# A change to a kernel

A Trainium2 kernel in Tile for eight cores. Each change is traced through the code before it is run; then its result is given, and at the end why.

## The inputs

From the reference program:

~~~python
D_MODEL = 2048
BATCH = 1
SEQ = 512
DEPTH = 2
NORM_EPS = 1e-6
BLOCK = 128
LRU_WIDTH = 1024
LRU_BLOCKS = 8
LRU_BLOCK_DIM = LRU_WIDTH // LRU_BLOCKS
CONV_WIDTH = 4
LRU_C = 8.0
SWA_Q_HEADS = 16
SWA_KV_HEADS = 2
SWA_HEAD_DIM = 64
SWA_GROUP = SWA_Q_HEADS // SWA_KV_HEADS
SWA_WIDTH = SWA_Q_HEADS * SWA_HEAD_DIM
SWA_KV_WIDTH = SWA_KV_HEADS * SWA_HEAD_DIM
WINDOW = 128
EVEN_SPLITS = [LRU_WIDTH, LRU_WIDTH, SWA_WIDTH, SWA_KV_WIDTH, SWA_KV_WIDTH, SWA_WIDTH]
EVEN_IN = sum(EVEN_SPLITS)
EVEN_MIX = LRU_WIDTH + SWA_WIDTH
MLA_HEADS = 8
MLA_Q_RANK = 768
MLA_KV_RANK = 512
MLA_NOPE = 128
MLA_ROPE = 64
MLA_V = 128
MLA_WIDTH = MLA_HEADS * MLA_V
ROPE_THETA = 10000.0
DIFF_HEADS = 8
DIFF_QK = 64
DIFF_V = 2 * DIFF_QK
DIFF_QK_WIDTH = DIFF_HEADS * 2 * DIFF_QK
DIFF_WIDTH = DIFF_HEADS * DIFF_V
DIFF_LAYER_IDX = 1
DIFF_LAMBDA_INIT = 0.8 - 0.6 * math.exp(-0.3 * DIFF_LAYER_IDX)
ODD_IN = sum(ODD_SPLITS)
ODD_MIX = MLA_WIDTH + DIFF_WIDTH
~~~

The reference program's inputs, by name, type and shape, before any split over the cores:

~~~text
x: bfloat16 [1, 512, 2048]
norm_gains: bfloat16 [2, 2048]
final_norm_gain: bfloat16 [2048]
l0_w_in: bfloat16 [2048, 4352]
l0_conv_w: bfloat16 [4, 1024]
l0_conv_b: bfloat16 [1024]
l0_gate_x_w: bfloat16 [8, 128, 128]
l0_gate_x_b: bfloat16 [8, 128]
l0_gate_a_w: bfloat16 [8, 128, 128]
l0_gate_a_b: bfloat16 [8, 128]
l0_lru_lambda: bfloat16 [1024]
l0_sinks: bfloat16 [16]
l0_w_out: bfloat16 [2048, 2048]
l1_w_in: bfloat16 [2048, 6464]
l1_q_norm: bfloat16 [768]
l1_w_uq: bfloat16 [768, 1536]
l1_kv_norm: bfloat16 [512]
l1_w_ukv: bfloat16 [512, 2048]
l1_lambda_q1: bfloat16 [64]
l1_lambda_k1: bfloat16 [64]
l1_lambda_q2: bfloat16 [64]
l1_lambda_k2: bfloat16 [64]
l1_subln: bfloat16 [128]
l1_w_out: bfloat16 [2048, 2048]
~~~

## The kernel

This version passes the check below.

~~~python
import math
import ml_dtypes
import numpy as np
import concourse.bass as bass
from concourse import mybir
AL = mybir.AluOpType
AF = mybir.ActivationFunctionType
AX = mybir.AxisListType
BF = mybir.dt.bfloat16
F16 = mybir.dt.float16
F32 = mybir.dt.float32
I32 = mybir.dt.int32
ALLC = ("core_a", "core_b", "hbm")
LAMBDA_INIT = 0.8 - 0.6 * math.exp(-0.3)
NEG = -1e9
def input_shard_spec():
    return {
        "final_norm_gain": (ALLC,),
        "l0_conv_w": (None, ALLC),
        "l0_conv_b": (ALLC,),
        "l0_gate_x_w": (ALLC, None, None),
        "l0_gate_x_b": (ALLC, None),
        "l0_gate_a_w": (ALLC, None, None),
        "l0_gate_a_b": (ALLC, None),
        "l0_lru_lambda": (ALLC,),
        "l0_sinks": (ALLC,),
        "l0_w_out": (None, ALLC),
        "l1_q_norm": (ALLC,),
        "l1_w_uq": (None, ALLC),
        "l1_kv_norm": (ALLC,),
        "l1_w_ukv": (None, ALLC),
        "l1_w_out": (None, ALLC),
    }
def _consts():
    bf = ml_dtypes.bfloat16
    i = np.arange(128)
    eye = np.eye(128, dtype=np.float32)
    prev = np.where(i[None, :] > i[:, None], 0.0, NEG)
    cur = np.where(i[None, :] <= i[:, None], 0.0, NEG)
    cb = np.concatenate([eye, prev, cur], 1).astype(bf)
    s = np.arange(512, dtype=np.float32)
    freq = (np.float32(10000.0) ** (-np.arange(32, dtype=np.float32) / np.float32(32))).astype(np.float32)
    ang = (freq[:, None] * s[None, :]).astype(np.float32)
    cos, sin = np.cos(ang), np.sin(ang)
    csq = np.concatenate([cos, cos, -sin, sin], 0).astype(np.float32)
    tk = np.zeros((96, 1024), np.float32)
    sel = np.zeros((96, 258), np.float32)
    for r in range(8):
        for p in range(8):
            d = 8 * r + p
            row = 12 * r + p
            tk[row, :512] = cos[d % 32]
            tk[row, 512:] = sin[d % 32]
            for half in (0, 64):
                sel[row, half + d] = 1.0
                if d < 32:
                    sel[row, 128 + half + d + 32] = 1.0
                else:
                    sel[row, 128 + half + d - 32] = -1.0
        sel[12 * r + 8, 256] = sel[12 * r + 9, 256] = 1.0
        sel[12 * r + 10, 257] = sel[12 * r + 11, 257] = 1.0
    return cb, csq, tk, sel.astype(np.float16)
def kernel(tc, ins, outs):
    nc = tc.nc
    out = outs[0]
    cb_np, csq_np, tk_np, sel_np = _consts()
    cb_d = nc.inline_tensor(cb_np, name="cb_d")
    csq_d = nc.inline_tensor(csq_np, name="csq_d")
    tk_d = nc.inline_tensor(tk_np, name="tk_d")
    sel_d = nc.inline_tensor(sel_np, name="sel_d")
    pid = nc.sync.partition_id()
    pidg = pid // 4
    groups = [list(range(8))]
    with tc.sbuf_pool(name="sb", bufs=1) as sb, tc.psum_pool(name="ps", bufs=1) as ps:
        def TB(shape, dt, name):
            return sb.tile(shape, dt, name=name)
        p0c = tc.sbuf_pool(name="p0", bufs=1)
        p0 = p0c.__enter__()
        def T0(shape, dt, name):
            return p0.tile(shape, dt, name=name)
        def PA(name, dt=F32):
            return ps.tile([128, 512], dt, name=name, tag="A", bufs=4)
        def PS(name, dt=F32):
            return ps.tile([128, 512 if dt == F32 else 1024], dt, name=name, tag="S", bufs=2)
        def PT(name, dt=F32):
            return ps.tile([128, 512 if dt == F32 else 1024], dt, name=name, tag="T", bufs=2)
        x_d = ins["x"][0].rearrange("(t p) d -> p t d", p=128)
        w0 = ins["l0_w_in"][:].rearrange("(k p) c -> p k c", p=128)
        w1 = ins["l1_w_in"][:].rearrange("(k p) c -> p k c", p=128)
        prm = TB([32, 128], BF, "prm")
        nc.vector.memset(prm[:], 0.0)
        cb = TB([128, 384], BF, "cb")
        nc.scalar.dma_start(cb[:], cb_d[:])
        nc.scalar.dma_start(prm[0:16, :], ins["norm_gains"][0].rearrange("(r c) -> r c", c=128))
        identb = cb[:, 0:128]
        xn = T0([128, 4, 2048], BF, "xn")
        wx = T0([128, 16, 128], BF, "wx")
        wq = T0([128, 16, 128], BF, "wq")
        wkv = T0([128, 16, 128], BF, "wkv")
        def ldx(j):
            nc.sync.dma_start(xn[:, :, 256 * j:256 * j + 256], x_d[:, :, 256 * j:256 * j + 256])
        for j in range(4):
            ldx(j)
        nc.sync.dma_start(wx[:, 0:8, :], w0[:, 0:8, bass.ds(pid * 128, 128)])
        for j in range(4, 8):
            ldx(j)
        nc.sync.dma_start(wx[:, 8:16, :], w0[:, 8:16, bass.ds(pid * 128, 128)])
        nc.sync.dma_start(wkv[:, :, 0:64], w0[:, :, bass.ds(pidg * 64 + 3072, 64)])
        nc.sync.dma_start(wkv[:, :, 64:128], w0[:, :, bass.ds(pidg * 64 + 3200, 64)])
        nc.sync.dma_start(wq[:], w0[:, :, bass.ds(pid * 128 + 2048, 128)])
        nc.gpsimd.dma_start(prm[16:20, :], ins["l0_conv_w"][:])
        nc.gpsimd.dma_start(prm[20:21, :], ins["l0_conv_b"][None, :])
        nc.gpsimd.dma_start(prm[21:22, :], ins["l0_gate_x_b"][:])
        nc.gpsimd.dma_start(prm[22:23, :], ins["l0_gate_a_b"][:])
        nc.gpsimd.dma_start(prm[23:24, :], ins["l0_lru_lambda"][None, :])
        nc.gpsimd.dma_start(prm[24:25, :], ins["l1_subln"][None, :])
        wgx = TB([128, 128], BF, "wgx")
        wga = TB([128, 128], BF, "wga")
        nc.gpsimd.dma_start(wgx[:], ins["l0_gate_x_w"][0])
        nc.gpsimd.dma_start(wga[:], ins["l0_gate_a_w"][0])
        rows = TB([1, 1024], BF, "rows")
        nc.gpsimd.dma_start(rows[0:1, 160:162], ins["l0_sinks"][None, :])
        wlg = T0([128, 16, 128], BF, "wlg")
        nc.sync.dma_start(wlg[:], w0[:, :, bass.ds(pid * 128 + 1024, 128)])
        wsg = T0([128, 16, 128], BF, "wsg")
        nc.sync.dma_start(wsg[:], w0[:, :, bass.ds(pid * 128 + 3328, 128)])
        nc.sync.dma_start(rows[0:1, 0:96], ins["l1_q_norm"][None, :])
        nc.sync.dma_start(rows[0:1, 96:160], ins["l1_kv_norm"][None, :])
        nc.sync.dma_start(rows[0:1, 256:512], ins["final_norm_gain"][None, :])
        for i, n in enumerate(("l1_lambda_q1", "l1_lambda_k1", "l1_lambda_q2", "l1_lambda_k2")):
            nc.sync.dma_start(rows[0:1, 512 + 64 * i:576 + 64 * i], ins[n][None, :])
        xo = T0([128, 4, 256], BF, "xo")
        nc.sync.dma_start(xo[:], x_d[:, :, bass.ds(pid * 256, 256)])
        g1r = TB([2, 128], BF, "g1r")
        nc.sync.dma_start(g1r[:], ins["norm_gains"][1].rearrange("(r c) -> r c", c=128)[bass.ds(pid * 2, 2), :])
        wo0 = T0([128, 16, 256], BF, "wo0")
        nc.sync.dma_start(wo0[:], ins["l0_w_out"][:].rearrange("(k p) c -> p k c", p=128))
        wlat = TB([128, 16, 168], BF, "wlat")
        nc.sync.dma_start(wlat[:, :, 0:96], w1[:, :, bass.ds(pid * 96, 96)])
        nc.sync.dma_start(wlat[:, :, 96:160], w1[:, :, bass.ds(pid * 64 + 768, 64)])
        nc.sync.dma_start(wlat[:, :, 160:168], w1[:, :, bass.ds(pid * 8 + 1280, 8)])
        wl1 = {n: sb.tile([128, 16, 128], BF, name="w_" + n) for n in ("dq", "dk", "dv", "mg", "dg")}
        wl1_off = {"dq": 2368, "dk": 3392, "dv": 4416, "mg": 1344, "dg": 5440}
        wuq = TB([128, 6, 256], BF, "wuq")
        wukv = TB([128, 4, 256], BF, "wukv")
        wo1 = TB([128, 16, 256], BF, "wo1")
        sel = TB([96, 258], F16, "sel")
        def gated(dst, src, after):
            if after is not None:
                idx = tuple([slice(0, 1)] + [0] * (len(dst.shape) - 2) + [slice(0, 1)])
                nc.gpsimd.tensor_copy(dst[idx], after)
            nc.sync.dma_start(dst, src)
        def load_w1(n, after):
            gated(wl1[n][:], w1[:, :, bass.ds(pid * 128 + wl1_off[n], 128)], after)
        load_w1("dq", None)
        load_w1("dk", None)
        ya_all = TB([128, 8, 512], F16, "ya_all")
        yb_all = TB([128, 8, 512], F16, "yb_all")
        hxf = [TB([128, 4128], F16, "hx0"), TB([128, 4128], F16, "hx1")]
        hx = [h[:, 0:4096].rearrange("p (r f) -> p r f", r=8) for h in hxf]
        ssq_all = TB([8, 512], F32, "ssq_all")
        gq = TB([128, 6, 512], F16, "gq")
        gkv = TB([128, 4, 512], F16, "gkv")
        g3 = TB([96, 512], F16, "g3")
        yd_all = ya_all
        rcv = [hxf[t // 2][:, 2064 * (t % 2):2064 * (t % 2) + 2064].bitcast(F32).rearrange("p (r f) -> p r f", r=8) for t in range(4)]
        identh = TB([128, 128], F16, "identh")
        onesf = TB([128, 128], F32, "onesf")
        onesb = TB([128, 128], BF, "onesb")
        p1_box = []
        def newton(v, n, name, scale, eps):
            vv = sb.tile([128, n], F32, name=name + "_v")
            nc.vector.tensor_scalar(vv[:], v, scale, eps, op0=AL.mult, op1=AL.add)
            y = sb.tile([128, n], F32, name=name + "_y")
            nc.vector.tensor_scalar(y[:].bitcast(I32), vv[:].bitcast(I32), -0.5, 1597463007.0, op0=AL.mult, op1=AL.add)
            a = sb.tile([128, n], F32, name=name + "_a")
            for _ in range(2):
                nc.vector.scalar_tensor_tensor(a[:], y[:], -0.5, y[:], op0=AL.mult, op1=AL.mult)
                nc.vector.tensor_tensor(a[:], a[:], vv[:], op=AL.mult)
                nc.vector.scalar_tensor_tensor(y[:], a[:], 1.5, y[:], op0=AL.add, op1=AL.mult)
            return y, vv
        def bcast_cols(col, name):
            hl = sb.tile([128, 2, 4], BF, name=name + "_hl")
            nc.vector.tensor_copy(hl[:, 0, :], col)
            nc.vector.tensor_tensor(hl[:, 1, :], col, hl[:, 0, :], op=AL.subtract)
            p = PT(name + "_p")
            for t in range(4):
                for e in range(2):
                    nc.tensor.matmul(p[:, 128 * t:128 * t + 128], lhsT=hl[:, e, t:t + 1].to_broadcast([128, 128]), rhs=identb, start=(e == 0), stop=(e == 1))
            r = (p1_box[0] if p1_box else sb).tile([128, 512], F32, name=name)
            nc.scalar.copy(r[:], p[:])
            return r
        with tc.manual_schedule(engines={mybir.EngineType.PE}), tc.collective(
            replica_groups=groups,
            shared_outs=[t[:] for t in (ya_all, yb_all, hxf[0], hxf[1], ssq_all, gq, gkv, g3)],
            sems=17,
        ) as cc:
            sems = iter(cc.sems)
            def allgather(dst, src, pattern, **sizes):
                s = next(sems)
                inc = cc.remote_dma_broadcast_einops(dst, src, remote_sem=s, repeat=pattern, sizes=sizes or None)
                cc.wait_inc(s, inc, acquire=[dst])
            queue = []
            def push(cost, fn):
                queue.append((cost, fn))
            def fill(n):
                while queue and (n > 0 or queue[0][0] == 0):
                    c, fn = queue.pop(0)
                    fn()
                    n -= c
            def drain():
                fill(10 ** 6)
            def mm_t(dst, w, kt, rhs, st, sp):
                nc.tensor.matmul(dst[:], lhsT=w[:, kt, :], rhs=rhs, start=st, stop=sp)
            epsc = TB([128, 1], F32, "epsc")
            nc.vector.memset(epsc[:], 1e-6)
            nc.vector.memset(onesf[:], 1.0)
            nc.vector.memset(onesb[:], 1.0)
            nc.vector.tensor_copy(identh[:], identb)
            g0p = PT("g0p", BF)
            nc.tensor.transpose(g0p[:, 0:16], prm[0:16, :], identb[0:16, 0:16])
            g0c = TB([128, 16], F32, "g0c")
            nc.vector.tensor_copy(g0c[:], g0p[:, 0:16])
            hT = T0([128, 16, 512], BF, "hT")
            pzx = PA("pzx")
            ssq0 = TB([128, 4, 3], F32, "ssq0")
            sqj = T0([128, 1024], BF, "sqj")
            sqv = T0([128, 1024], BF, "sqv")
            def xtr(j):
                tp = PS("tp", BF)
                for m in range(2):
                    for t in range(4):
                        c0 = 256 * j + 128 * m
                        nc.tensor.transpose(tp[:, 512 * m + 128 * t:512 * m + 128 * t + 128], xn[:, t, c0:c0 + 128], identb)
                for m in range(2):
                    kt = 2 * j + m
                    nc.vector.tensor_scalar(hT[:, kt, :], tp[:, 512 * m:512 * m + 512], g0c[:, kt:kt + 1], None, op0=AL.mult)
                if j in (3, 5, 7):
                    c0, c1 = {3: (0, 1024), 5: (1024, 1536), 7: (1536, 2048)}[j]
                    for t in range(4):
                        if j != 5 and t == 3:
                            nc.vector.tensor_tensor_reduce(out=sqv[:, 0:c1 - c0], in0=xn[:, t, c0:c1], in1=xn[:, t, c0:c1], scale=1.0, scalar=0.0,
                                                           op0=AL.mult, op1=AL.add, accum_out=ssq0[:, t, j // 2 - 1:j // 2])
                        else:
                            nc.scalar.activation(sqj[:, 0:c1 - c0], xn[:, t, c0:c1], AF.Square, accum_out=ssq0[:, t, j // 2 - 1:j // 2])
            def zx(kt):
                mm_t(pzx, wx, kt, hT[:, kt, :], kt == 0, kt == 15)
            for j in range(4):
                xtr(j)
            kz = T0([128, 2, 512], F16, "kz")
            nc.gpsimd.memset(kz[:], 0.0)
            vz = T0([128, 4, 2, 128], F16, "vz")
            nc.gpsimd.memset(vz[:], 0.0)
            xin = T0([128, 516], F16, "xin")
            nc.gpsimd.memset(xin[:, 0:3], 0.0)
            for kt in range(4):
                zx(kt)
            xtr(4)
            for kt in range(4, 8):
                zx(kt)
            prp = PT("prp", BF)
            nc.tensor.transpose(prp[:, 0:32], prm[:], identb[0:32, 0:32])
            prc = TB([128, 40], F32, "prc")
            nc.vector.tensor_copy(prc[:, 0:32], prp[:, 0:32])
            nc.vector.tensor_scalar(prc[:, 34:36], prc[:, 21:23], 0.5, None, op0=AL.mult)
            sp4 = TB([128, 2], F32, "sp4")
            nc.scalar.activation(sp4[:, 0:1], prc[:, 23:24], AF.Softplus, scale=-1.0)
            nc.scalar.activation(sqj[:, 0:1], sp4[:, 0:1], AF.Sqrt)
            nc.vector.tensor_scalar(sp4[:, 1:2], sp4[:, 0:1], -4.0, None, op0=AL.mult)
            nc.vector.tensor_scalar(sp4[:, 0:1], sp4[:, 0:1], 4.0, None, op0=AL.mult)
            subl = TB([128, 1], F32, "subl")
            nc.vector.tensor_scalar(subl[:], prc[:, 24:25], 0.5 * (1.0 - LAMBDA_INIT), None, op0=AL.mult)
            cdg = T0([128, 4, 128], BF, "cdg")
            for i in range(4):
                nc.gpsimd.tensor_scalar(cdg[:, i, :], identb, prc[:, 16 + i:17 + i], None, op0=AL.mult)
            for j in range(5, 8):
                xtr(j)
            bcp = PT("bcp")
            nc.tensor.matmul(bcp[:, 160:162], lhsT=onesb[0:1, :], rhs=rows[0:1, 160:162], start=True, stop=True)
            gbc = TB([128, 512], F32, "gbc")
            nc.vector.tensor_copy(gbc[:, 160:162], bcp[:, 160:162])
            sink = gbc[:, 160:162]
            nsink = TB([128, 2], F32, "nsink")
            nc.vector.tensor_scalar(nsink[:], sink, -1.0, None, op0=AL.mult)
            for kt in range(8, 16):
                zx(kt)
            ss0 = TB([128, 4], F32, "ss0")
            nc.vector.tensor_reduce(ss0[:], ssq0[:], axis=AX.X, op=AL.add)
            inv0 = TB([128, 4], F32, "inv0")
            nc.scalar.activation(inv0[:], ss0[:], AF.Sqrt, bias=epsc[:, 0:1], scale=1.0 / 2048)
            r0 = TB([128, 4], F32, "r0")
            nc.vector.reciprocal(r0[:], inv0[:])
            pzkv, pzq = PA("pzkv"), PA("pzq")
            for t in range(4):
                for k4 in range(4):
                    def f(t=t, k4=k4):
                        for kt in range(4 * k4, 4 * k4 + 4):
                            nc.tensor.matmul(pzkv[:, 128 * t:128 * t + 128], lhsT=hT[:, kt, 128 * t:128 * t + 128], rhs=wkv[:, kt, :], start=(kt == 0), stop=(kt == 15))
                    push(1, f)
            kk = T0([128, 4, 128], F16, "kk")
            def kv_out():
                zkv = pzkv[:].rearrange("p (t c) -> p t c", t=4)
                r0b = r0[:].unsqueeze(2).to_broadcast([128, 4, 64])
                nc.vector.tensor_tensor(kk[:, :, 0:64], zkv[:, :, 0:64], r0b, op=AL.mult)
                nc.vector.tensor_tensor(vz[:, :, 0, 0:64], zkv[:, :, 64:128], r0b, op=AL.mult)
                nc.gpsimd.tensor_copy(kk[:, :, 64:128], kk[:, :, 0:64])
                nc.gpsimd.tensor_copy(vz[:, :, 1, 64:128], vz[:, :, 0, 0:64])
            push(0, kv_out)
            def k_tr():
                ktp = PT("ktp", F16)
                for t in range(4):
                    nc.tensor.transpose(ktp[:, 128 * t:128 * t + 128], kk[:, t, :], identh[:])
                nc.scalar.copy(kz[0:64, 0, :], ktp[0:64, 0:512])
                nc.vector.tensor_copy(kz[64:128, 1, :], ktp[64:128, 0:512])
            fill(7)
            rb0 = bcast_cols(r0[:], "rb0")
            nc.vector.tensor_tensor(xin[:, 3:515], pzx[:], rb0[:], op=AL.mult)
            nc.scalar.activation(sqj[:, 0:1], rb0[:, 0:1], AF.Tanh)
            qT = T0([128, 512], F16, "qT")
            for kt in range(16):
                push(1, lambda kt=kt: mm_t(pzq, wq, kt, hT[:, kt, :], kt == 0, kt == 15))
                if kt == 5:
                    push(1, k_tr)
            push(0, lambda: nc.vector.scalar_tensor_tensor(qT[:], pzq[:], 0.125, rb0[:], op0=AL.mult, op1=AL.mult))
            fill(7)
            pcv = PT("pcv")
            for i in range(4):
                nc.tensor.matmul(pcv[:], lhsT=cdg[:, i, :], rhs=xin[:, i:i + 512], start=(i == 0), stop=(i == 3))
            xc = T0([128, 512], F16, "xc")
            nc.scalar.activation(xc[:], pcv[:], AF.Identity, bias=prc[:, 20:21])
            fill(5)
            pgi, pgr = PA("pgi"), PA("pgr")
            nc.tensor.matmul(pgr[:], lhsT=wga[:], rhs=xc[:], start=True, stop=True)
            nc.tensor.matmul(pgi[:], lhsT=wgx[:], rhs=xc[:], start=True, stop=True)
            ti = T0([128, 512], F32, "ti")
            tr = T0([128, 512], F32, "tr")
            nc.scalar.activation(tr[:], pgr[:], AF.Tanh, bias=prc[:, 35:36], scale=0.5)
            la = T0([128, 512], F32, "la")
            lt = T0([128, 512], F32, "lt")
            nc.scalar.activation(la[:], tr[:], AF.Exp, bias=sp4[:, 1:2], scale=sp4[:, 1:2])
            nc.scalar.activation(lt[:], tr[:], AF.Tanh, bias=sp4[:, 0:1], scale=sp4[:, 0:1])
            nc.scalar.activation(ti[:], pgi[:], AF.Tanh, bias=prc[:, 34:35], scale=0.5)
            a2 = T0([128, 512], F32, "a2")
            nc.gpsimd.tensor_tensor(a2[:], la[:], la[:], op=AL.mult)
            nc.vector.scalar_tensor_tensor(a2[:], a2[:], 1.0, lt[:], op0=AL.add, op1=AL.mult)
            nc.scalar.activation(a2[:], a2[:], AF.Sqrt, scale=0.25)
            uu = T0([128, 512], F32, "uu")
            nc.vector.scalar_tensor_tensor(uu[:], ti[:], 1.0, xc[:], op0=AL.add, op1=AL.mult)
            nc.vector.tensor_tensor(uu[:], uu[:], a2[:], op=AL.mult)
            hh = T0([128, 512], F32, "hh")
            nc.vector.tensor_tensor_scan(hh[:], la[:], uu[:], 0.0, op0=AL.mult, op1=AL.add)
            drain()
            pzl, pzs = PA("pzl"), PA("pzs")
            gl, tl = T0([128, 512], F32, "gl"), T0([128, 512], F32, "tl")
            ya = T0([128, 512], F16, "ya")
            for kt in range(16):
                push(1, lambda kt=kt: mm_t(pzl, wlg, kt, hT[:, kt, :], kt == 0, kt == 15))
            def ya_out():
                nc.vector.tensor_tensor(gl[:], pzl[:], rb0[:], op=AL.mult)
                nc.scalar.activation(tl[:], gl[:], AF.Tanh, scale=0.5)
                nc.vector.scalar_tensor_tensor(gl[:], tl[:], 1.0, gl[:], op0=AL.add, op1=AL.mult)
                nc.vector.scalar_tensor_tensor(ya[:], hh[:], 0.5, gl[:], op0=AL.mult, op1=AL.mult)
                allgather(ya_all[:], ya[:], "R p f -> S p R f")
            push(0, ya_out)
            for kt in range(16):
                push(1, lambda kt=kt: mm_t(pzs, wsg, kt, hT[:, kt, :], kt == 0, kt == 15))
            gs, ts_ = lt, tr
            def gs_out():
                nc.vector.tensor_tensor(gs[:], pzs[:], rb0[:], op=AL.mult)
                nc.scalar.activation(ts_[:], gs[:], AF.Tanh, scale=0.5)
                nc.vector.scalar_tensor_tensor(gs[:], ts_[:], 1.0, gs[:], op0=AL.add, op1=AL.mult)
            push(0, gs_out)
            pw = T0([128, 4, 2, 256], F16, "pw")
            pwT = T0([128, 4, 4, 128], F16, "pwT")
            st4 = TB([128, 4, 12], F32, "st4")
            def swa_sc(n):
                sc = PS("sc")
                lo = 0 if n else 128
                for h in range(2):
                    nc.tensor.matmul(sc[:, 256 * h + lo:256 * h + 256], lhsT=identb, rhs=cb[:, 128 + lo:384], start=True, stop=False)
                    nc.tensor.matmul(sc[:, 256 * h + lo:256 * h + 256], lhsT=qT[:, 128 * n:128 * n + 128],
                                     rhs=kz[:, h, 128 * n - 128 + lo:128 * n + 128], start=False, stop=True)
                sv = sc[:].rearrange("p (h k) -> p h k", h=2)[:, :, lo:256]
                nm, es, den = st4[:, n, 0:2], st4[:, n, 2:4], st4[:, n, 4:6]
                nc.vector.tensor_reduce(nm, sv, axis=AX.X, op=AL.max, negate=True)
                nc.vector.tensor_tensor(nm, nm, nsink[:], op=AL.min)
                nc.vector.tensor_tensor(es, nm, sink, op=AL.add)
                for h in range(2):
                    nc.scalar.activation(pw[:, n, h, lo:256], sc[:, 256 * h + lo:256 * h + 256], AF.Exp, bias=st4[:, n, h:h + 1], accum_out=st4[:, n, 4 + h:5 + h])
                nc.scalar.activation(es, es, AF.Exp)
                nc.vector.tensor_tensor(den, den, es, op=AL.add)
                nc.vector.reciprocal(den, den)
                for h in range(2):
                    nc.vector.tensor_scalar(pw[:, n, h, lo:256], pw[:, n, h, lo:256], st4[:, n, 4 + h:5 + h], None, op0=AL.mult)
            def swa_tr(n):
                tpp = PT("tpp", F16)
                lo = 0 if n else 128
                for h in range(2):
                    for b in range(lo // 128, 2):
                        nc.tensor.transpose(tpp[:, 256 * h + 128 * b:256 * h + 128 * b + 128], pw[:, n, h, 128 * b:128 * b + 128], identh[:])
                if n:
                    nc.scalar.copy(pwT[:, n, :, :].rearrange("p a b -> p (a b)"), tpp[:, 0:512])
                else:
                    for h in range(2):
                        nc.vector.tensor_copy(pwT[:, n, 2 * h + 1, :], tpp[:, 256 * h + 128:256 * h + 256])
            def swa_pv(n):
                todo = [(h, b) for h in range(2) for b in range(0 if n else 1, 2)]
                for i, (h, b) in enumerate(todo):
                    nc.tensor.matmul(po[:, 128 * n:128 * n + 128], lhsT=vz[:, n - 1 + b, h, :], rhs=pwT[:, n, 2 * h + b, :], start=(i == 0), stop=(i == len(todo) - 1))
            px = {}
            def px_res(m):
                px[m] = PA("px%d" % m)
                for t in range(4):
                    nc.tensor.matmul(px[m][:, 128 * t:128 * t + 128], lhsT=xo[:, t, 128 * m:128 * m + 128], rhs=identb, start=(t == 0), stop=False)
            def px_a(m, r):
                nc.tensor.matmul(px[m][:], lhsT=wo0[:, r, 128 * m:128 * m + 128], rhs=ya_all[:, r, :], start=False, stop=False)
            swa_sc(0)
            swa_sc(1)
            fill(8)
            po = PA("po")
            swa_tr(0)
            swa_sc(2)
            fill(6)
            swa_tr(1)
            swa_pv(0)
            swa_sc(3)
            fill(7)
            swa_tr(2)
            swa_pv(1)
            fill(7)
            swa_pv(2)
            swa_tr(3)
            drain()
            nc.tensor.transpose(g0p[:, 16:18], g1r[:], identb[0:2, 0:2])
            nc.vector.tensor_copy(prc[:, 32:34], g0p[:, 16:18])
            px_res(0)
            swa_pv(3)
            yb = T0([128, 512], F16, "yb")
            nc.vector.scalar_tensor_tensor(yb[:], gs[:], 0.5, po[:], op0=AL.mult, op1=AL.mult)
            allgather(yb_all[:], yb[:], "R p f -> S p R f")
            load_w1("dv", pwT[0:1, 2, 0, 0:1])
            load_w1("dg", yb[0:1, 0:1])
            px_res(1)
            for m in range(2):
                for r in range(8):
                    px_a(m, r)
            bcp2 = PT("bcp2")
            nc.tensor.matmul(bcp2[:, 0:160], lhsT=onesb[0:1, :], rhs=rows[0:1, 0:160], start=True, stop=True)
            nc.tensor.matmul(bcp2[:, 256:512], lhsT=onesb[0:1, :], rhs=rows[0:1, 256:512], start=True, stop=True)
            nc.vector.tensor_copy(gbc[:, 0:160], bcp2[:, 0:160])
            nc.vector.tensor_copy(gbc[:, 256:512], bcp2[:, 256:512])
            lprod = TB([1, 2, 64], F32, "lprod")
            rl = rows[0:1, 512:768].rearrange("p (a b c) -> p a b c", a=2, b=2)
            nc.vector.tensor_tensor(lprod[:], rl[:, :, 0, :], rl[:, :, 1, :], op=AL.mult)
            lsum = TB([1, 4], F32, "lsum")
            nc.vector.tensor_reduce(lsum[:, 0:2], lprod[:], axis=AX.X, op=AL.add)
            nc.scalar.activation(lsum[:, 0:2], lsum[:, 0:2], AF.Exp)
            nc.vector.tensor_tensor(lsum[:, 2:3], lsum[:, 1:2], lsum[:, 0:1], op=AL.subtract)
            nc.vector.tensor_scalar(lsum[:, 2:3], lsum[:, 2:3], -LAMBDA_INIT, None, op0=AL.add)
            plam = PT("plam")
            nc.tensor.matmul(plam[:, 0:1], lhsT=onesf[0:1, :], rhs=lsum[:, 2:3], start=True, stop=True)
            nlam = TB([128, 1], F32, "nlam")
            nc.vector.tensor_copy(nlam[:], plam[:, 0:1])
            x1b = TB([128, 2, 512], BF, "x1b")
            h1 = TB([128, 2, 512], F16, "h1")
            sq1 = TB([128, 2, 512], BF, "sq1")
            pq1 = PT("pq1")
            for m in range(2):
                for r in range(8):
                    nc.tensor.matmul(px[m][:], lhsT=wo0[:, 8 + r, 128 * m:128 * m + 128], rhs=yb_all[:, r, :], start=False, stop=(r == 7))
                nc.vector.scalar_tensor_tensor(h1[:, m, :], px[m][:], prc[:, 32 + m:33 + m], rb0[:], op0=AL.mult, op1=AL.mult)
                nc.scalar.activation(sq1[:, m, :], px[m][:], AF.Square)
                allgather(hx[m], h1[:, m, :], "R p f -> S p R f")
                nc.scalar.copy(x1b[:, m, :], px[m][:])
            for m in range(2):
                nc.tensor.matmul(pq1[0:1, :], lhsT=onesb[:, 0:1], rhs=sq1[:, m, :], start=(m == 0), stop=(m == 1))
            sqr = TB([1, 512], F32, "sqr")
            nc.vector.tensor_copy(sqr[:], pq1[0:1, :])
            allgather(ssq_all[:], sqr[:], "R p f -> S (R p) f")
            dkz = TB([128, 2, 512], F16, "dkz")
            nc.gpsimd.memset(dkz[:], 0.0)
            p0c.__exit__(None, None, None)
            p1c = tc.sbuf_pool(name="p1", bufs=1, reuse_waits="tile")
            p1 = p1c.__enter__()
            p1_box.append(p1)
            def T1(shape, dt, name):
                return p1.tile(shape, dt, name=name)
            csq = T1([128, 512], F32, "csq")
            tk = T1([96, 1024], F32, "tk")
            plat = [PA("plat0"), PA("plat1")]
            pdq, pdk = PA("pdq"), PA("pdk")
            pdv = {}
            def latd(t):
                return plat[t // 2][:, 168 * (t % 2):168 * (t % 2) + 168]
            def nat(m, r, dst, w, n, per):
                for t in range(4):
                    nc.tensor.matmul(dst(t), lhsT=hx[m][:, r, 128 * t:128 * t + 128], rhs=w[:, 2 * r + m, :n],
                                     start=(m == 0 and r == 0 and t % per == 0), stop=(m == 1 and r == 7 and t % per == per - 1))
            def tra(m, r, dst, w):
                mm_t(dst, w, 2 * r + m, hx[m][:, r, :], m == 0 and r == 0, m == 1 and r == 7)
            def lat_m(m):
                for r in range(8):
                    nat(m, r, latd, wlat, 168, 2)
            def dv_m(m, r):
                if m == 0 and r == 0:
                    pdv["p"] = PA("pdv")
                nat(m, r, lambda t: pdv["p"][:, 128 * t:128 * t + 128], wl1["dv"], 128, 4)
            sc_m = 192.0 ** -0.5
            lat_m(0)
            for r in range(8):
                tra(0, r, pdq, wl1["dq"])
            for r in range(8):
                tra(0, r, pdk, wl1["dk"])
            lat_m(1)
            for r in range(4):
                tra(1, r, pdq, wl1["dq"])
            ps1 = PT("ps1")
            for t in range(4):
                nc.tensor.matmul(ps1[:, t:t + 1], lhsT=ssq_all[:, 128 * t:128 * t + 128], rhs=onesf[0:8, 0:1], start=True, stop=True)
            r1, _ = newton(ps1[:, 0:4], 4, "nr1", 1.0 / 2048, 1e-6)
            r1s = T1([128, 4], F32, "r1s")
            nc.vector.tensor_tensor(r1s[:], r1[:], inv0[:], op=AL.mult)
            for r in range(4, 8):
                tra(1, r, pdq, wl1["dq"])
            for r in range(4):
                tra(1, r, pdk, wl1["dk"])
            rb1 = bcast_cols(r1s[:], "rb1")
            gated(wuq[:, :, 0:192], ins["l1_w_uq"][:].rearrange("(p t) c -> p t c", t=6), r1s[0:1, 1:2])
            gated(wukv[:], ins["l1_w_ukv"][:].rearrange("(p t) c -> p t c", t=4), r1s[0:1, 2:3])
            gated(csq[:], csq_d[:], r1s[0:1, 0:1])
            gated(tk[:], tk_d[:], r1s[0:1, 1:2])
            gated(sel[:], sel_d[:], r1s[0:1, 2:3])
            nc.gpsimd.tensor_copy(wuq[:, :, 192:224], wuq[:, :, 160:192])
            nc.gpsimd.tensor_copy(wuq[:, :, 224:256], wuq[:, :, 128:160])
            lath = T1([128, 4, 172], F16, "lath")
            lss = T1([128, 4, 2], F32, "lss")
            lsj = T1([128, 96], BF, "lsj")
            for t in range(4):
                nc.vector.scalar_tensor_tensor(lath[:, t, 0:160], latd(t)[:, 0:160], r1s[:, t:t + 1], gbc[:, 0:160], op0=AL.mult, op1=AL.mult)
            for t in range(4):
                nc.scalar.activation(lsj[:, 0:96], latd(t)[:, 0:96], AF.Square, scale=r1s[:, t:t + 1], accum_out=lss[:, t, 0:1])
                nc.scalar.activation(lsj[:, 0:64], latd(t)[:, 96:160], AF.Square, scale=r1s[:, t:t + 1], accum_out=lss[:, t, 1:2])
            for i in range(2):
                nc.vector.tensor_tensor(lath[:, 2 * i:2 * i + 2, 160:168], plat[i][:, 0:336].rearrange("p (t c) -> p t c", t=2)[:, :, 160:168],
                                        r1s[:, 2 * i:2 * i + 2].unsqueeze(2).to_broadcast([128, 2, 8]), op=AL.mult)
            lh = lath[:, :, 168:172].rearrange("p t (a b) -> p t a b", b=2)
            nc.vector.tensor_copy(lh[:, :, :, 0], lss[:])
            nc.vector.tensor_tensor(lh[:, :, :, 1], lss[:], lh[:, :, :, 0], op=AL.subtract)
            sA, sB = T1([96, 512], F16, "sA"), T1([76, 512], F16, "sB")
            for r in range(4, 8):
                tra(1, r, pdk, wl1["dk"])
            dqT = T1([128, 512], F16, "dqT")
            nc.vector.scalar_tensor_tensor(dqT[:], pdq[:], 0.125, rb1[:], op0=AL.mult, op1=AL.mult)
            for c in range(2):
                hs = slice(64 * c, 64 * c + 64)
                nc.vector.tensor_tensor(dkz[hs, c, :], pdk[hs, :], rb1[hs, :], op=AL.mult)
            tpl = PT("tpl", F16)
            for t in range(4):
                nc.tensor.transpose(tpl[0:96, 128 * t:128 * t + 128], lath[:, t, 0:96], identh[:])
            nc.vector.tensor_copy(sA[:], tpl[0:96, 0:512])
            allgather(gq[:], sA[:], "R (i t) s -> S (R i) t s", t=6)
            dv = T1([128, 4, 128], F16, "dv")
            for m in range(2):
                for r in range(8):
                    push(1, lambda m=m, r=r: dv_m(m, r))
            push(0, lambda: nc.vector.tensor_tensor(dv[:], pdv["p"][:].rearrange("p (t c) -> p t c", t=4), r1s[:].unsqueeze(2).to_broadcast([128, 4, 128]), op=AL.mult))
            def lat_b():
                tplb = PT("tplb", F16)
                for t in range(4):
                    nc.tensor.transpose(tplb[0:76, 128 * t:128 * t + 128], lath[:, t, 96:172], identh[:])
                nc.scalar.copy(sB[:], tplb[0:76, 0:512])
                allgather(gkv[:], sB[0:64, :], "R (i t) s -> S (R i) t s", t=4)
                allgather(g3[:], sB[64:76, :], "R p s -> S (R p) s")
            pdg = PA("pdg")
            for m in range(2):
                for r in range(8):
                    push(1, lambda m=m, r=r: nat(m, r, lambda t: pdg[:, 128 * t:128 * t + 128], wl1["dg"], 128, 4))
            gd, td = T1([128, 4, 128], F32, "gd"), T1([128, 4, 128], F32, "td")
            def gd_out():
                nc.vector.tensor_tensor(gd[:], pdg[:].rearrange("p (t c) -> p t c", t=4), r1s[:].unsqueeze(2).to_broadcast([128, 4, 128]), op=AL.mult)
                nc.scalar.activation(td[:], gd[:], AF.Tanh, scale=0.5)
                nc.vector.scalar_tensor_tensor(gd[:], td[:], 1.0, gd[:], op0=AL.add, op1=AL.mult)
            push(0, gd_out)
            pqn, pqr, pkn, pvm, pmg = {}, {}, {}, {}, {}
            qn, qr, kn, krT = (T1([128, 512], F16, n) for n in ("qn", "qr", "kn", "krT"))
            vm = T1([128, 4, 128], F16, "vm")
            rr = {}
            gm, tm = T1([128, 512], F32, "gm"), T1([128, 512], F32, "tm")
            def stats():
                psl = PT("psl")
                for t in range(4):
                    nc.tensor.matmul(psl[:, 2 * t:2 * t + 2], lhsT=g3[:, 128 * t:128 * t + 128], rhs=sel[:, 256:258], start=True, stop=True)
                lsv = T1([128, 2, 4], F32, "lsv")
                pslv = psl[:, 0:8].rearrange("p (t a) -> p t a", a=2)
                nc.vector.tensor_scalar(lsv[:, 0, :], pslv[:, :, 0], 1.0 / 768, None, op0=AL.mult)
                nc.vector.tensor_scalar(lsv[:, 1, :], pslv[:, :, 1], 1.0 / 512, None, op0=AL.mult)
                rr["rqk"], _ = newton(lsv[:].rearrange("p a t -> p (a t)"), 8, "nrq", 1.0, 1e-6)
            def stats_b():
                rqk = rr["rqk"]
                rr["q"] = bcast_cols(rqk[:, 0:4], "rbq")
                rr["k"] = bcast_cols(rqk[:, 4:8], "rbk")
                rr["csr"] = T1([128, 512], F32, "csr")
                nc.gpsimd.tensor_tensor(rr["csr"][:], csq[:], rr["q"][:], op=AL.mult)
            krc = T1([96, 2, 512], F16, "krc")
            def kr_pre():
                nc.gpsimd.tensor_tensor(krc[:, 0, :], g3[:], tk[:, 0:512], op=AL.mult)
                nc.gpsimd.tensor_tensor(krc[:, 1, :], g3[:], tk[:, 512:1024], op=AL.mult)
            def kr():
                pkr = PT("pkr")
                nc.tensor.matmul(pkr[:], lhsT=sel[:, 0:128], rhs=krc[:, 0, :], start=True, stop=False)
                nc.tensor.matmul(pkr[:], lhsT=sel[:, 128:256], rhs=krc[:, 1, :], start=False, stop=True)
                nc.scalar.copy(krT[:], pkr[:])
            def up(box, name, w, c0, g, t, nt):
                if t == 0:
                    box["p"] = PA(name)
                nc.tensor.matmul(box["p"][:], lhsT=w[:, t, c0:c0 + 128], rhs=g[:, t, :], start=(t == 0), stop=(t == nt - 1))
            push(0, kr_pre)
            for t in range(6):
                push(1, lambda t=t: up(pqn, "pqn", wuq, 0, gq, t, 6))
            push(1, stats_b)
            push(0, lambda: nc.vector.scalar_tensor_tensor(qn[:], pqn["p"][:], sc_m, rr["q"][:], op0=AL.mult, op1=AL.mult))
            for t in range(4):
                push(1, lambda t=t: up(pkn, "pkn", wukv, 0, gkv, t, 4))
            push(0, lambda: nc.vector.tensor_tensor(kn[:], pkn["p"][:], rr["k"][:], op=AL.mult))
            for t in range(6):
                push(1, lambda t=t: up(pqr, "pqr", wuq, 128, gq, t, 6))
            push(0, lambda: nc.vector.scalar_tensor_tensor(qr[:], pqr["p"][:], sc_m, rr["csr"][:], op0=AL.mult, op1=AL.mult))
            push(1, kr)
            for m in range(2):
                for r in range(8):
                    def f(m=m, r=r):
                        if m == 0 and r == 0:
                            pmg["p"] = PA("pmg")
                        tra(m, r, pmg["p"], wl1["mg"])
                    push(1, f)
            def gm_out():
                nc.vector.tensor_tensor(gm[:], pmg["p"][:], rb1[:], op=AL.mult)
                nc.scalar.activation(tm[:], gm[:], AF.Tanh, scale=0.5)
                nc.vector.scalar_tensor_tensor(gm[:], tm[:], 1.0, gm[:], op0=AL.add, op1=AL.mult)
            push(0, gm_out)
            for s_ in range(4):
                def f(s_=s_):
                    if s_ == 0:
                        pvm["p"] = PA("pvm")
                    for t in range(4):
                        nc.tensor.matmul(pvm["p"][:, 128 * s_:128 * s_ + 128], lhsT=gkv[:, t, 128 * s_:128 * s_ + 128], rhs=wukv[:, t, 128:256], start=(t == 0), stop=(t == 3))
                push(1, f)
            push(0, lambda: nc.vector.tensor_tensor(vm[:], pvm["p"][:].rearrange("p (t c) -> p t c", t=4), rr["rqk"][:, 4:8].unsqueeze(2).to_broadcast([128, 4, 128]), op=AL.mult))
            pod = {}
            pd_ = T1([128, 2, 4, 512], F16, "pd_")
            std = T1([128, 4, 8], F32, "std")
            aT = T1([128, 4, 512], F16, "aT")
            od = T1([128, 4, 128], F32, "od")
            odq = T1([128, 128], F32, "odq")
            def diff_sc(i):
                n = 128 * (i + 1)
                sc2 = []
                for c in range(2):
                    sc = PS("scd")
                    sc2.append(sc)
                    nc.tensor.matmul(sc[:, 0:n], lhsT=dqT[:, 128 * i:128 * i + 128], rhs=dkz[:, c, 0:n], start=True, stop=False)
                    nc.tensor.matmul(sc[:, n - 128:n], lhsT=identb, rhs=cb[:, 256:384], start=False, stop=True)
                    nc.vector.tensor_reduce(std[:, i, c:c + 1], sc[:, 0:n], axis=AX.X, op=AL.max, negate=True)
                    nc.scalar.activation(pd_[:, c, i, 0:n], sc[:, 0:n], AF.Exp, bias=std[:, i, c:c + 1], accum_out=std[:, i, 2 + c:3 + c])
                nc.vector.reciprocal(std[:, i, 4:6], std[:, i, 2:4])
                nc.vector.scalar_tensor_tensor(std[:, i, 6:7], std[:, i, 5:6], nlam[:, 0:1], std[:, i, 2:3], op0=AL.mult, op1=AL.mult)
                nc.vector.scalar_tensor_tensor(pd_[:, 0, i, 0:n], pd_[:, 1, i, 0:n], std[:, i, 6:7], pd_[:, 0, i, 0:n], op0=AL.mult, op1=AL.add)
            def diff_tr(i):
                n = 128 * (i + 1)
                tpd = PT("tpd", F16)
                for b in range(i + 1):
                    nc.tensor.transpose(tpd[:, 128 * b:128 * b + 128], pd_[:, 0, i, 128 * b:128 * b + 128], identh[:])
                nc.scalar.copy(aT[:, i, 0:n], tpd[:, 0:n])
            def diff_pv(i):
                if not pod:
                    pod["p"] = PA("pod")
                for b in range(i + 1):
                    nc.tensor.matmul(pod["p"][:, 128 * i:128 * i + 128], lhsT=aT[:, i, 128 * b:128 * b + 128], rhs=dv[:, b, :], start=(b == 0), stop=(b == i))
                nc.vector.tensor_scalar(od[:, i, :], pod["p"][:, 128 * i:128 * i + 128], std[:, i, 4:5], None, op0=AL.mult)
                nc.scalar.activation(odq[:], od[:, i, :], AF.Square, accum_out=std[:, i, 7:8])
            fill(5)
            diff_sc(3)
            fill(3)
            lat_b()
            load_w1("mg", sB[0:1, 3:4])
            gated(wo1[:], ins["l1_w_out"][:].rearrange("(k p) c -> p k c", p=128), sB[0:1, 4:5])
            fill(7)
            diff_sc(2)
            fill(7)
            diff_tr(3)
            fill(5)
            diff_pv(3)
            diff_sc(1)
            fill(4)
            diff_tr(2)
            stats()
            fill(4)
            diff_pv(2)
            diff_sc(0)
            fill(4)
            diff_tr(1)
            fill(4)
            diff_pv(1)
            diff_tr(0)
            fill(4)
            diff_pv(0)
            rd, _ = newton(std[:, :, 7], 4, "nrd", 1.0 / 128, 1e-6)
            nc.vector.tensor_tensor(od[:], od[:], gd[:], op=AL.mult)
            ydn = T1([128, 4, 128], F16, "ydn")
            nc.vector.tensor_tensor(ydn[:], od[:], rd[:].unsqueeze(2).to_broadcast([128, 4, 128]), op=AL.mult)
            yd = T1([128, 512], F16, "yd")
            def yd_out():
                tpy = PT("tpy", F16)
                for t in range(4):
                    nc.tensor.transpose(tpy[:, 128 * t:128 * t + 128], ydn[:, t, :], identh[:])
                nc.vector.tensor_scalar(yd[:], tpy[:, 0:512], subl[:, 0:1], None, op0=AL.mult)
                allgather(yd_all[:], yd[:], "R p f -> S p R f")
            pm = T1([128, 4, 512], F16, "pm")
            pmT = T1([128, 4, 512], F16, "pmT")
            stm = T1([128, 4, 4], F32, "stm")
            yc = [T1([128, 128], F16, "yc%d" % t) for t in range(4)]
            yc_t = yb_all[:].rearrange("p r f -> p (r f)").rearrange("p (t r f) -> p t r f", t=4, r=8)
            pf = {}
            def mla_sc(i):
                n = 128 * (i + 1)
                q0 = slice(128 * i, 128 * i + 128)
                sc = PS("scm")
                nc.tensor.matmul(sc[:, 0:n], lhsT=qn[:, q0], rhs=kn[:, 0:n], start=True, stop=False)
                nc.tensor.matmul(sc[:, 0:n], lhsT=qr[:, q0], rhs=krT[:, 0:n], start=False, stop=False)
                nc.tensor.matmul(sc[:, n - 128:n], lhsT=identb, rhs=cb[:, 256:384], start=False, stop=True)
                nc.vector.tensor_reduce(stm[:, i, 0:1], sc[:, 0:n], axis=AX.X, op=AL.max, negate=True)
                nc.scalar.activation(pm[:, i, 0:n], sc[:, 0:n], AF.Exp, bias=stm[:, i, 0:1], accum_out=stm[:, i, 1:2])
                nc.vector.reciprocal(stm[:, i, 1:2], stm[:, i, 1:2])
                nc.vector.tensor_scalar(pm[:, i, 0:n], pm[:, i, 0:n], stm[:, i, 1:2], None, op0=AL.mult)
            def mla_tr(i):
                n = 128 * (i + 1)
                tpm = PT("tpm", F16)
                for b in range(i + 1):
                    nc.tensor.transpose(tpm[:, 128 * b:128 * b + 128], pm[:, i, 128 * b:128 * b + 128], identh[:])
                nc.scalar.copy(pmT[:, i, 0:n], tpm[:, 0:n])
            def mla_pv(i):
                q0 = slice(128 * i, 128 * i + 128)
                poc = PT("poc")
                for b in range(i + 1):
                    nc.tensor.matmul(poc[:, 0:128], lhsT=vm[:, b, :], rhs=pmT[:, i, 128 * b:128 * b + 128], start=(b == 0), stop=(b == i))
                nc.vector.scalar_tensor_tensor(yc[i][:], poc[:, 0:128], 0.5, gm[:, q0], op0=AL.mult, op1=AL.mult)
                allgather(yc_t[:, i], yc[i][:], "R p f -> S p R f")
            def pf_d(t, r4):
                tt = slice(128 * t, 128 * t + 128)
                if r4 == 0:
                    pf[t] = PA("pf%d" % t)
                    for m in range(2):
                        nc.tensor.matmul(pf[t][:, 128 * m:128 * m + 128], lhsT=x1b[:, m, tt], rhs=identb, start=(m == 0), stop=False)
                for r in range(4 * r4, 4 * r4 + 4):
                    nc.tensor.matmul(pf[t][:, 0:256], lhsT=yd_all[:, r, tt], rhs=wo1[:, 8 + r, :], start=False, stop=False)
            out_d = out[0].rearrange("(t p) d -> t p d", p=128)
            snd = [T1([128, 129], F32, "snd%d" % t) for t in range(4)]
            fsq = T1([128, 256], F32, "fsq")
            fst = T1([128, 4], F32, "fst")
            def fin(t):
                for r in range(8):
                    nc.tensor.matmul(pf[t][:, 0:256], lhsT=yc_t[:, t, r, :], rhs=wo1[:, r, :], start=False, stop=(r == 7))
                nc.vector.tensor_tensor(snd[t][:, 0:128].bitcast(BF), pf[t][:, 0:256], gbc[:, 256:512], op=AL.mult)
                nc.scalar.activation(fsq[:], pf[t][:, 0:256], AF.Square, accum_out=snd[t][:, 128:129])
                allgather(rcv[t], snd[t][:], "R p f -> S p R f")
                nc.vector.tensor_reduce(fst[:, t:t + 1], rcv[t][:, :, 128], axis=AX.X, op=AL.add)
                rf = T1([128, 1], F32, "rf%d" % t)
                nc.scalar.activation(rf[:], fst[:, t:t + 1], AF.Sqrt, bias=epsc[:, 0:1], scale=1.0 / 2048)
                nc.vector.reciprocal(rf[:], rf[:])
                ob = p1.tile([128, 8, 256], BF, name="ob%d" % t)
                nc.vector.tensor_scalar(ob[:], rcv[t][:, :, 0:128].bitcast(BF), rf[:, 0:1], None, op0=AL.mult)
                nc.sync.dma_start(out_d[t], ob[:].rearrange("p r c -> p (r c)"))
            for t in (3, 2, 1, 0):
                for r4 in range(2):
                    push(2, lambda t=t, r4=r4: pf_d(t, r4))
            fill(9)
            yd_out()
            mla_sc(3)
            mla_sc(2)
            fill(15)
            mla_tr(3)
            mla_sc(1)
            fill(2)
            mla_pv(3)
            mla_tr(2)
            mla_sc(0)
            fill(2)
            mla_pv(2)
            mla_tr(1)
            fill(2)
            mla_pv(1)
            mla_tr(0)
            fill(2)
            mla_pv(0)
            drain()
            for t in (3, 2, 1, 0):
                fin(t)
            p1c.__exit__(None, None, None)
~~~

## The check

Each version is built for the chip and then run in the instruction-level simulator with its race detector on. The run must end, and the outputs must be finite and agree with the reference within bounds. A version can fail by a data race, a semaphore race, a deadlock, NaN or inf, wrong values, a read of memory that it has not written, or a refusal by the build. The simulator fills memory that was never written with NaN and refuses most reads of bytes that still belong to an earlier tile. Tile gives a tile its slot at its first write; tiles of one tag take their slots in the order in which the code first writes them, while other ready work may be reordered; a deadlock over slots is found when the kernel is built.

## Change 1, to the kernel above

~~~diff
--- before.py
+++ after.py
@@ -3,6 +3,7 @@
 import numpy as np
 import concourse.bass as bass
 from concourse import mybir
+from concourse.replica_groups import get_cc_xor_peer_info
 AL = mybir.AluOpType
 AF = mybir.ActivationFunctionType
 AX = mybir.AxisListType
@@ -164,6 +165,8 @@
         g3 = TB([96, 512], F16, "g3")
         yd_all = ya_all
         rcv = [hxf[t // 2][:, 2064 * (t % 2):2064 * (t % 2) + 2064].bitcast(F32).rearrange("p (r f) -> p r f", r=8) for t in range(4)]
+        for h in hxf:
+            nc.gpsimd.memset(h[:, 4096:4128], 0.0)
         identh = TB([128, 128], F16, "identh")
         onesf = TB([128, 128], F32, "onesf")
         onesb = TB([128, 128], BF, "onesb")
@@ -754,7 +757,20 @@
                 for r in range(4 * r4, 4 * r4 + 4):
                     nc.tensor.matmul(pf[t][:, 0:256], lhsT=yd_all[:, r, tt], rhs=wo1[:, 8 + r, :], start=False, stop=False)
             out_d = out[0].rearrange("(t p) d -> t p d", p=128)
-            snd = [T1([128, 129], F32, "snd%d" % t) for t in range(4)]
+            snd = [rcv[t][:, 0, :] for t in range(4)]
+            def gather_to_rank0(t):
+                s = next(sems)
+                for arm in tc.SwitchCoreId([mybir.EngineType.Pool], n=128):
+                    rank = arm.logical % 8
+                    if rank:
+                        peer = get_cc_xor_peer_info(arm.logical, rank)
+                        cc.remote_dma(rcv[t][:, rank, :], snd[t], remote_sem=s, pid=peer.peer_pid,
+                                      routing_id=peer.peer_routing_id, dma_engine_mask=peer.peer_dma_mask)
+                    else:
+                        total = 0
+                        for r in range(1, 8):
+                            total += get_cc_xor_peer_info(arm.logical + r, r).peer_dma_mask.bit_count()
+                        cc.wait_inc(s, total, acquire=[rcv[t]])
             fsq = T1([128, 256], F32, "fsq")
             fst = T1([128, 4], F32, "fst")
             def fin(t):
@@ -762,7 +778,7 @@
                     nc.tensor.matmul(pf[t][:, 0:256], lhsT=yc_t[:, t, r, :], rhs=wo1[:, r, :], start=False, stop=(r == 7))
                 nc.vector.tensor_tensor(snd[t][:, 0:128].bitcast(BF), pf[t][:, 0:256], gbc[:, 256:512], op=AL.mult)
                 nc.scalar.activation(fsq[:], pf[t][:, 0:256], AF.Square, accum_out=snd[t][:, 128:129])
-                allgather(rcv[t], snd[t][:], "R p f -> S p R f")
+                gather_to_rank0(t)
                 nc.vector.tensor_reduce(fst[:, t:t + 1], rcv[t][:, :, 128], axis=AX.X, op=AL.add)
                 rf = T1([128, 1], F32, "rf%d" % t)
                 nc.scalar.activation(rf[:], fst[:, t:t + 1], AF.Sqrt, bias=epsc[:, 0:1], scale=1.0 / 2048)
~~~

### Trace

1. Hunks in order.
 - An import adds `get_cc_xor_peer_info`.
 - A Pool `memset` writes columns 4096:4128 of both `hxf` tiles, before the collective opens.
 - `snd` changes from four `[128, 129]` F32 tiles in `p1` to the views `rcv[t][:, 0, :]`, and `gather_to_rank0` is added. It takes one semaphore per call, switches over core ids on Pool, sends with `cc.remote_dma` on ranks 1 to 7 and waits on rank 0.
 - `fin` calls it in place of the last `allgather`.
 - No PSUM bank or pool tag changes. `p1` loses four tiles, so space shrinks.

2. Shapes and bytes of `rcv`. Each `hxf` is 4128 F16 elements. `rcv[0]` covers 0:2064 of `hx0` and `rcv[1]` covers 2064:4128. As F32, 2064 F16 are 1032 words, which is 8 × 129. Row r of `rcv[t]` is words 129r to 129r+128. `snd[t]` is row 0: `[128, 129]`, byte offset 0 or 4128, both multiples of 4. `snd[t][:, 0:128].bitcast(BF)` gives `[128, 256]`, matching `pf[t][:, 0:256]`. `snd[t][:, 128:129]` is one F32 word. All operands are SBUF or PSUM on DVE and ACT, so they are legal. The memset is SBUF on Pool, also legal.

3. Semaphore count. `sems=17`. The calls are ya, yb, hx twice, ssq, gq, gkv, g3, yd, yc four times: 13. `gather_to_rank0` runs for t = 3, 2, 1, 0, and `s = next(sems)` stands outside the arm loop, so four more are taken. The total is 17, as before, and the same `s` is used by every core for a given t.

4. Does the peer arithmetic target rank 0 on every core? With logical 5, rank is 5, and the call is `get_cc_xor_peer_info(5, 5)`; 5 xor 5 is 0. With logical 13, rank is 5 and 13 xor 5 is 8, the base of its group. The destination row is `rank`, which is 1 to 7, and rank 0 fills row 0 through `snd`. Rows 0 to 7 are then complete on rank 0 in the column order of the old broadcast, provided R follows the logical id, as `pid`-based slicing suggests.

5. Does the wait count all senders? Rank 0 sums `peer_dma_mask.bit_count()` for r = 1 to 7, with `(arm.logical + r, r)`, the pair each sender uses. The wait total therefore follows the same seven masks. One increment per mask bit is the evident intent; the helper's body is left out. No sender reuses `s`, and a total over all senders cannot be met early by a subset. No semaphore race is visible. Ranks 1 to 7 neither wait nor receive, so no wait is left without an increment there.

6. Can a peer write rank 0's `hx` bytes while rank 0 still reads them as layer-1 input? The readers are `nat` and `tra`: lat, dq, dk, dv, dg, mg. A peer reaches `gather_to_rank0(3)` after its `fin(3)` matmuls read `yc_t[:, 3]` and after `pf_d` read `yd_all`. Rank 0's `yd` needs `gd` (pdg), `dv`, `dqT` and `dkz`. Its `yc[3]` needs `gm`, hence all 16 pmg matmuls, and its lat results feed `gq` and `gkv`. Each of these sends follows the last of those `hx` reads through data, and peers wait on the full increments. The order holds for every t, since `pf_d` for all t precedes `drain()` and `gm` is complete before any `yc`.

7. Does a local slot-0 write overtake local readers? `snd[3]` lies in `hx1` and is written by DVE and ACT after the same chain; Tile tracks the `hxf` access. DVE writes words 0:128 and ACT writes word 128, so the two do not overlap. Rank 0's incoming rows 1 to 7 do not overlap row 0. While rank 0 reduces `rcv[3]`, arrivals for `rcv[2]` land in the other half of `hx1`.

8. Is the memset ordered before remote traffic? It touches 4096:4128, which on rank 0 is later the tail of row 7 of `rcv[1]` and `rcv[3]`. It is traced before `tc.collective` takes `hxf[0][:]` and `hxf[1][:]` as `shared_outs`. Peer 7 writes there only at the end, after many exchanges with rank 0. How the collective announces readiness is not printed.

9. What do ranks 1 to 7 compute after the switch? They run `tensor_reduce` on `rcv[t][:, :, 128]` with only row 0 fresh. Rows 1 to 7 hold gathered `h1` in F16, plus the zeroed tail. Last word of `rcv[1]`: F16 elements 4126 and 4127, inside the memset. All bytes are written, so there is no unwritten read. That is exactly what the memset closes.

10. Are those values finite? An F16 pair read as F32 takes its exponent from the upper half; a finite F16 exponent of at most 30 gives an F32 exponent below 255, so there is no NaN or inf on reading. BF16 readings are finite likewise. The reduce can sum signed junk, however. An `h1` below about -3.9 reads as a few hundred negative, against an own sum of 256 squares. `AF.Sqrt` of a negative sum would be NaN on that core. This depends on data and is possible, not certain.

11. Does that junk reach the check? Ranks 1 to 7 still execute `nc.sync.dma_start(out_d[t], ...)` into their own `out`, with wrong content. The lines that select which core's `out` is compared are not printed. Rank 0's `out` is complete: `rcv[t]` is acquired, all eight squares are summed, and the scaling and order are unchanged. The name `gather_to_rank0` and the padding memset indicate a design in which only rank 0's output is meant to count.

12. Engine neighbours and hang risk. The arms run on Pool, whose earlier work is done by `fin`. Rank 0's wait blocks the readers of `rcv[t]`; peers' sends need nothing from rank 0 after `yc`. All cores have sent `yc` for every t before the first `fin`, so no cycle appears.

13. Weighing. Rank 0's path is sound in bytes, count and order. The riskiest access is the remote write into rank 0's former `hx` rows, closed by peers' wait on `yc_t[:, t]`, itself behind `gm`. The remaining doubt is the stale rows on ranks 1 to 7: wrong outputs there, if those cores are examined, or NaN from the square root. The forecast is a narrow pass, with NaN on another rank as the leading alternative.

Verdict before the run: it passes the check (chance of passing: 54 in 100).

### Result

The version passed the check.

## Why change 1 passed

A near version read memory that it had not written, or went out of bounds:

~~~text
concourse.bass_interp.WorkerFailure: Worker process crashed during simulation: 2 (exit code 1), 4 (exit code 1), 5 (exit code 1), 7 (exit code 1), 8 (exit code 1)
Worker 2 raised RuntimeError: Attempt to read data for sbuf tensor hx1_174 (id: 33) accessed memory that's partially uninitialized
(The other workers' errors are in this exception's `raised`, and on stderr.)
~~~

From that version to this one:

~~~diff
--- before.py
+++ after.py
@@ -166,4 +166,6 @@
         yd_all = ya_all
         rcv = [hxf[t // 2][:, 2064 * (t % 2):2064 * (t % 2) + 2064].bitcast(F32).rearrange("p (r f) -> p r f", r=8) for t in range(4)]
+        for h in hxf:
+            nc.gpsimd.memset(h[:, 4096:4128], 0.0)
         identh = TB([128, 128], F16, "identh")
         onesf = TB([128, 128], F32, "onesf")
~~~

The easiest place to break is the tail of `hxf` on ranks 1 to 7. The lines `allgather(hx[m], ...)` fill only columns 0:4096 of each 4128-column tile. `rcv[1]` and `rcv[3]` end at column 4128: their row 7 spans F16 columns 3870 to 4127, so its words 113 to 128 lie in 4096:4128.

The old `allgather(rcv[t], snd[t][:], ...)` wrote those words on every core. `gather_to_rank0` writes remote rows on rank 0 only, yet every core still runs `nc.vector.tensor_reduce(fst[:, t:t + 1], rcv[t][:, :, 128], ...)` and the scaling of `rcv[t][:, :, 0:128]`.

The rule comes from the check: a DVE read of memory never written is refused. The near version lacks the memset, and its workers 2, 4, 5, 7 and 8 crashed; worker 2 found `hx1_174` "partially uninitialized". `fin(3)` runs first and `rcv[3]` lies in `hx1`, so the reader is likely that reduce, at word 128 of row 7.

`nc.gpsimd.memset(h[:, 4096:4128], 0.0)` writes exactly those 32 columns. The rest of rows 1 to 7 holds gathered `h1`: stale, but written. On rank 0, `cc.wait_inc(s, total, acquire=[rcv[t]])` makes the later reads wait for all seven senders.

On a chip. No chip run of this version is shown, and a pass in the simulator leaves that open.

The trace in hindsight. Step 9 decided it: ranks 1 to 7 read the tail, and the memset is what makes those bytes written.

Step 6 is false in "`pf_d` for all t precedes `drain()`". Counting the pushes and fills, five of the eight `pf_d` pieces run in `fill` calls and three inside `drain()`: the second for t = 1 and both for t = 0. All still precede the first `fin`, so its conclusion stands.

Step 5 says too much in "Ranks 1 to 7 neither wait nor receive". Their arms announce no count, but the reduce comes after the arms join, and there it waits for the largest total that any arm announced. The join itself raises the count on the other ranks to that total, so no wait is left open and the step's conclusion holds.

Steps 4 and 5 rested on the unprinted body of `get_cc_xor_peer_info`. Step 8 left the collective's readiness open, and step 12 assumed Pool's earlier work was done. The simulator reported no fault over any of these. The doubts of steps 10 and 11 caused no failure here, but the run does not show which cores' `out` was compared.

To carry over. When a broadcast into a reused buffer becomes a gather to one rank, check which bytes the other ranks still read there and who writes each of them first, padding beyond the earlier tensor included.
